# A change to a kernel

A Trainium2 kernel in raw Bass. Each change is traced through the code before it is run; then its result is given, and at the end why.

## The inputs

From the reference program:

~~~python
D_MODEL = 1024
BATCH = 1
SEQ = 2048
DEPTH = 1
DEC_BATCH = 8
DEC_SEQ = 8
PAST_LEN = 8192
PAGE_SIZE = 128
HEAD_DIM = 64
H_A = 8
Q_LORA = 384
KV_LORA = 256
QK_NOPE = 64
QK_ROPE = 32
V_HEAD = 64
H_B = 4
DILATED_PATTERNS = ((128, 1), (512, 4), (2048, 16))
WIN_MAX = 2048
ROT_DIM = HEAD_DIM // 4
H_C = 4
N_MEM = 256
MIX_A = H_A * V_HEAD
MIX_B = H_B * HEAD_DIM
MIX_C = H_C * HEAD_DIM
MIX_WIDTH = MIX_A + MIX_B + MIX_C
ROPE_THETA = 500000.0
EPS = 1e-6
Q_BLOCK = 128
ATT_SCALE = HEAD_DIM ** -0.5
MLA_SCALE = (QK_NOPE + QK_ROPE) ** -0.5
PROJ_SIZES = (Q_LORA, KV_LORA, QK_ROPE, MIX_B, MIX_B, MIX_B, MIX_C, MIX_WIDTH)
D_PROJ = sum(PROJ_SIZES)
SPLIT_POINTS = tuple(int(c) for c in np.cumsum(PROJ_SIZES)[:-1])
kernel_name = 'hymba_mla_dilated_memxattn_decode_step'
_drawn_inputs = setup_inputs
def setup_inputs(seed: int = 0) -> dict:
    key = jax.random.key(seed)
    ks = jax.random.split(key, 21)
    n_pages = PAST_LEN // PAGE_SIZE
    n_used = DEC_BATCH * n_pages
    n_pool = n_used + n_used // 4
    buf_len = min(WIN_MAX, PAST_LEN)
    def normal(k, shape, scale=1.0):
        return jax.random.normal(k, shape, jnp.float32) * scale
    def gain(k, n):
        return 1.0 + normal(k, (DEPTH, n), 0.01)
    page_table = jax.random.permutation(ks[5], n_pool)[:n_used].reshape(DEC_BATCH, n_pages).astype(jnp.int32)
    return {
        'x_prompt': normal(ks[0], (BATCH, SEQ, D_MODEL)),
        'x_sample': normal(ks[1], (DEC_BATCH, DEC_SEQ, D_MODEL)),
        'mem_prompt': normal(ks[2], (BATCH, N_MEM, D_MODEL)),
        'cache_ckv': normal(ks[3], (DEPTH, n_pool, PAGE_SIZE, KV_LORA)),
        'cache_krope': normal(ks[4], (DEPTH, n_pool, PAGE_SIZE, QK_ROPE)),
        'page_table': page_table,
        'cache_win_k': normal(ks[6], (DEPTH, DEC_BATCH, buf_len, H_B, HEAD_DIM)),
        'cache_win_v': normal(ks[7], (DEPTH, DEC_BATCH, buf_len, H_B, HEAD_DIM)),
        'cache_mem_k': normal(ks[8], (DEPTH, DEC_BATCH, N_MEM, H_C, HEAD_DIM)),
        'cache_mem_v': normal(ks[9], (DEPTH, DEC_BATCH, N_MEM, H_C, HEAD_DIM)),
        'norm_in': gain(ks[10], D_MODEL),
        'w_in': normal(ks[11], (DEPTH, D_MODEL, D_PROJ), D_MODEL ** -0.5),
        'q_a_norm': gain(ks[12], Q_LORA),
        'w_uq': normal(ks[13], (DEPTH, Q_LORA, H_A, QK_NOPE + QK_ROPE), Q_LORA ** -0.5),
        'kv_a_norm': gain(ks[14], KV_LORA),
        'w_uk': normal(ks[15], (DEPTH, KV_LORA, H_A, QK_NOPE), KV_LORA ** -0.5),
        'w_uv': normal(ks[16], (DEPTH, KV_LORA, H_A, V_HEAD), KV_LORA ** -0.5),
        'mem_norm': gain(ks[17], D_MODEL),
        'w_mem_kv': normal(ks[18], (DEPTH, D_MODEL, 2 * MIX_C), D_MODEL ** -0.5),
        'w_out': normal(ks[19], (DEPTH, MIX_WIDTH, D_MODEL), MIX_WIDTH ** -0.5),
        'norm_final': 1.0 + normal(ks[20], (D_MODEL,), 0.01),
    }
def setup_inputs(seed=0):
    import zlib
    import numpy as np
    out = dict(_drawn_inputs(seed))
    spreads = {}
    factors = {'cache_ckv': 7.248,
     'cache_krope': 8.0,
     'norm_in': 5.728,
     'q_a_norm': 8.0,
     'kv_a_norm': 5.792,
     'mem_norm': 5.769,
     'norm_final': 5.872}
    for name, (base, spread) in spreads.items():
        noise = np.random.default_rng([zlib.crc32(name.encode()), seed]).standard_normal(out[name].shape)
        drawn = base * np.exp(spread * noise) if base else spread * noise
        out[name] = jnp.asarray(drawn.astype(out[name].dtype))
    for name, factor in factors.items():
        out[name] = (out[name] * factor).astype(out[name].dtype)
    return out
~~~

## The kernel

This version passes the check below. Parts that the changes do not touch are left out, as marked.

~~~python
# ... lines 1 to 4 stand in the diff
F32 = mybir.dt.float32
F32R = mybir.dt.float32r
I32 = mybir.dt.int32
ALU = mybir.AluOpType
ACT = mybir.ActivationFunctionType
AXX = mybir.AxisListType.X
P = 128
D = 1024
DK = D // P
SEQ = 2048
NT_PROMPT = SEQ // P
DEC_B, DEC_T = 8, 8
# ... lines 17 to 19 left out
H_A, NOPE, ROPE, VH = 8, 64, 32, 64
QL, KVL = 384, 256
H_B, H_C, HD = 4, 4, 64
ROT = HD // 4
NMEM = 256
MIX_A = H_A * VH
# ... lines 26 to 29 left out
MLA_SCALE = (NOPE + ROPE) ** -0.5
NEG = -1e30
LOWEST = -3e38
CHUNKS = [(0, QL + ROPE), (QL + ROPE, KVL + 256), (QL + ROPE + KVL + 256, 512), (QL + ROPE + KVL + 256 + 512, 256)]
W_COLS = sum(n for _, n in CHUNKS)
NC = len(CHUNKS)
FB_CQ, FB_CKV, FB_QC, FB_KR, FB_QB, FB_KB, FB_N = 0, 3, 5, 7, 8, 10, 12
class Buffers:
# ... lines 38 to 40 left out
    def sb(self, name, shape, dt=F32):
        return self.stack.enter_context(self.nc.sbuf_tensor(f"{self.prefix}_{name}", shape, dt, side=self.side))
    def ps(self, name, shape):
        return self.stack.enter_context(self.nc.psum_tensor(f"{self.prefix}_{name}", shape, F32))
    def sem(self, name):
        self.sems.append(self.nc.alloc_semaphore(f"{self.prefix}_{name}"))
# ... lines 47 to 56 left out
def input_projection(nc, io, in_rms, mkT, mv):
    RAW = 3
    with ExitStack() as stack:
# ... lines 60 to 66 left out
        ident = b.sb("ident", [P, P])
# ... lines 68 to 70 left out
        rows = b.sb("rows", [P, 2, D])
# ... lines 72 to 112 left out
        def _(sp):
# ... lines 114 to 135 left out
            sp.dma_start(ident[:], io["ident"]).then_inc(consts, 16)
# ... lines 137 to 140 left out
            def store(n, u):
                sp.wait_ge(rope_done, n + 3)
                sp.wait_ge(act_evac, NC * n + 2 * NC)
                t = bass.ds(n * P, P)
                sp.dma_start(io["ckv_out"][t, :], ckv[:, u, :]).then_inc(stored, 16)
                sp.dma_start(io["kr_out"][t, :], kr[:, u, :]).then_inc(stored, 16)
                sp.dma_start(io["wk_out"][t, :].rearrange("t (h d) -> t h d", d=HD), qkb[:, u, H_B:, :]).then_inc(stored, 16)
                sp.dma_start(io["wv_out"][t, :], vb[:, u, :]).then_inc(stored, 16)
                sp.wait_ge(stored, n * 64 + 64)
                sp.sem_inc(staging_free, 1)
# ... lines 151 to 169 left out
        def _(pool):
            def store(n, u):
                t = bass.ds(n * P, P)
                dst = io["featT"].rearrange("(f p) t -> p f t", p=P)
                for g in range(3):
                    pool.wait_ge(tr_evac, n * 3 + g + 3)
                    if g == 1:
                        pool.dma_start(dst[:, 4:7, t], featT[:, g, 0:3, :]).then_inc(featT_stored, 16)
                        pool.dma_start(io["featT"][FB_KR * P:FB_KR * P + ROPE, t], featT[0:ROPE, g, 3, :]).then_inc(featT_stored, 16)
                    else:
                        pool.dma_start(dst[:, 4 * g:4 * g + 4, t], featT[:, g, :, :]).then_inc(featT_stored, 16)
                pool.wait_ge(featT_stored, n * 64 + 64)
                pool.sem_inc(featT_free, 3)
# ... lines 183 to 188 left out
        def _(act):
            act.sem_inc(rows_used, 2)
            act.sem_inc(act_evac, NC)
            def split(n, k, u):
                act.wait_ge(x_loaded[u], k * 32 + 32)
                act.wait_ge(proj_done, n * NC + NC)
                act.activation(x_hi[:, u, :, :], x_raw[:, u, :, :], ACT.Copy).then_inc(x_high, 1)
            def tile(n, k, u, last=False):
# ... lines 197 to 211 left out
                act.activation(kr_in[:, u, :], acc[:, 0, QL:QL + ROPE], ACT.Copy, scale=r[:, u, 0:1]).then_inc(act_evac, 1)
                act.wait_ge(dve_evac, n * 2 + 4)
                act.activation(qkb[:, u, 0:H_B, :], acc[:, 1, KVL:].rearrange("p (h d) -> p h d", d=HD), ACT.Copy, scale=r[:, u, 0:1]).then_inc(act_evac, 1)
                act.wait_ge(proj_done, n * NC + 2 * NC + 3)
                act.activation(qkb[:, u, H_B:, :], acc[:, 2, 0:256].rearrange("p (h d) -> p h d", d=HD), ACT.Copy, scale=r[:, u, 0:1])
                act.activation(vb[:, u, :], acc[:, 2, 256:512], ACT.Copy, scale=r[:, u, 0:1]).then_inc(act_evac, 1)
                act.wait_ge(proj_done, n * NC + 2 * NC + 4)
                act.activation(qc[:, u, :], acc[:, 3, 0:256], ACT.Copy, scale=r[:, u, 0:1]).then_inc(act_evac, 1)
            act.wait_ge(gained, 16)
            for k in range(DK):
                act.wait_ge(w_loaded[k % RAW], 16 * (k // RAW + 1))
                act.activation(w_hi[:, k, :], w_raw[:, k % RAW, :], ACT.Copy, scale=gain[:, k:k + 1]).then_inc(w_high, 1)
                if k == 0:
                    act.wait_ge(x_first, 16)
                    act.activation(x_hi[:, 0, :, :], x_raw[:, 0, :, :], ACT.Copy).then_inc(x_high, 1)
# ... lines 227 to 238 left out
            for t in range(MT):
                act.wait_ge(mem_projected, t + 1)
                act.activation(mem_kv[:, t, :], mem_acc[:, t, :], ACT.Copy, scale=mem_r[:, t:t + 1]).then_inc(mem_kept, 1)
            act.wait_ge(mem_kept, MT)
            act.activation(mv[:], mem_kv[:, :, 256:512], ACT.Copy).then_inc(mem_kept, 1)
        @block.vector
        def _(dve):
# ... lines 246 to 252 left out
            def tile(n, u, last=False):
# ... lines 254 to 263 left out
                dve.tensor_scalar(v[:, u, 1:3], v[:, u, 1:3], EPS, None, ALU.add).then_inc(v_done, 1)
# ... lines 265 to 289 left out
                dve.tensor_tensor(y2, bt[:, 2, :, :], bt[:, 3, :, :], ALU.add).then_inc(rope_done, 1)
# ... lines 291 to 314 left out
            dve.tensor_scalar(mem_v[:], mem_ss[:], 1.0 / D, EPS, ALU.mult, ALU.add).then_inc(mem_mean, 1)
# ... lines 316 to 321 left out
        def _(pe):
# ... lines 323 to 334 left out
            def transposes(n, u):
# ... lines 336 to 338 left out
                groups = [[cq[:, u, 0:P], cq[:, u, P:2 * P], cq[:, u, 2 * P:], ckv[:, u, 0:P]],
# ... lines 340 to 385 left out
class Host:
    CH, CW = 512, 256
# ... lines 388 to 391 left out
        self.ident = self.buf[:, self.RAW:]
# ... lines 393 to 397 left out
class LatentWeights:
    CH = 512
# ... lines 400 to 415 left out
def prompt_windows_and_memory(nc, io, mkT, mv, ahead):
    REC = 256 + 2 * H_B
    NBUF, PART = 4, SEQ // 4
    with ExitStack() as stack:
# ... lines 420 to 425 left out
        ident = b.sb("ident", [P, P])
# ... lines 427 to 429 left out
        probs = b.sb("probs", [P, 2, H_B, 2 * P])
# ... lines 431 to 441 left out
        outT = b.sb("outT", [P, 2, 2, P])
        scores = b.ps("scores", [P, 2, 2, H_B // 2, 2 * P])
        turned = b.ps("turned", [P, 2, H_B, 2, HD])
        outs = b.ps("outs", [P, 4, P])
        back = b.ps("back", [P, 512])
# ... lines 447 to 449 left out
        turned_done, turned_act, turned_dve, out_done, out_kept, back_done, result_done, dropped, part_done = (
# ... lines 451 to 487 left out
        def strided(buf, seg, w, i, q, back, n):
            if seg == "d16":
                return buf[:, :, :].rearrange("p h (m r) -> p h r m", r=16)[:, :, bass.ds(w, 1), :].rearrange("p h o m -> p h (o m)")
            if seg == "d4":
                lo = (q - back) * P
# ... lines 493 to 501 left out
        def _(sp):
# ... lines 503 to 521 left out
            def slot(w, i, q, s, seg, stages, first):
                if 0 in stages and seg != "mem":
# ... lines 524 to 526 left out
                    for j in range(n):
                        at = 2 - n + j
# ... lines 529 to 563 left out
        def _(pool):
# ... lines 565 to 614 left out
            def stage(w, i, q, s, seg, first):
# ... lines 616 to 619 left out
                src = xT if seg == "mem" else qT
# ... lines 621 to 629 left out
        def _(pe):
            pe.wait_ge(consts, 16)
            def slot(w, i, q, s, seg, stages, first):
# ... lines 633 to 643 left out
                if 2 in stages:
# ... lines 645 to 652 left out
                    for g in range(2):
                        for j in range(2 - n, 2):
                            for h in (2 * g, 2 * g + 1):
                                val = mv[:, j, h * HD:(h + 1) * HD] if seg == "mem" else v_tile[:, qv, j, h * HD:(h + 1) * HD]
# ... lines 657 to 711 left out
        def _(dve):
# ... lines 713 to 716 left out
            def slot(w, i, q, s, seg, stages, first):
                base = s * NT_PROMPT
                if 0 in stages:
# ... lines 720 to 728 left out
                    add = zeros if seg == "mem" else mask
# ... lines 730 to 777 left out
        rows = H_A * DEC_T
# ... lines 779 to 784 left out
class PromptState:
    CH = 512
    def __init__(self, b):
        self.val = b.sb("val", [P, NT_PROMPT, H_A, VH])
# ... lines 789 to 793 left out
def prompt_latent_projections(nc, io, prompt, sample, ahead, host):
    CH = 512
    NCK = SEQ // CH
    OUTS_V, OUTS_K, OUTS_Q = 4, 4, 6
    PER = OUTS_V + OUTS_K + OUTS_Q
    Q_ORDER = (0, 4, 1, 5, 2, 3)
    SWAP_HALVES = list(range(ROPE // 2, ROPE)) + list(range(ROPE // 2))
    BANKS = 7
# ... lines 802 to 804 left out
    Q = H_A * DEC_T
    by_head = lambda ap: ap.rearrange("p s (h t) -> p h s t", t=DEC_T)
    QK, KK = QL // P, KVL // P
    with ExitStack() as stack:
# ... lines 809 to 815 left out
        val, q_nope, q_rope, k_nope = prompt.val, prompt.q_nope, prompt.q_rope, prompt.k_nope
# ... lines 817 to 830 left out
        ident = b.sb("ident", [P, P])
# ... lines 832 to 867 left out
        def _(sp):
# ... lines 869 to 880 left out
            for c in range(NCK):
# ... lines 882 to 884 left out
                if c == 0:
# ... lines 886 to 891 left out
                    sp.dma_start(ident[:], io["ident"]).then_inc(new_loaded, 16)
# ... lines 893 to 899 left out
                if c == NCK - 1:
# ... lines 901 to 905 left out
                    sp.dma_start(host.qn_raw[:, 0, :], io["mla_qn"][0:P, 0:host.CW]).then_inc(host.first_loaded, 16)
                    sp.dma_start(host.qr_raw[:, 0, :], io["mla_qr"][0:P, 0:host.CW]).then_inc(host.first_loaded, 16)
# ... lines 908 to 1012 left out
        def _(act):
            def split_ckv(c):
                act.wait_ge(ckv_loaded, 16 * c + 16)
                act.wait_ge(projected, (c - 1) * PER + OUTS_V + OUTS_K)
                act.activation(ckv_hi[:], ckv_raw[:], ACT.Copy).then_inc(ckv_high, 1)
            def split_cq(c):
# ... lines 1019 to 1021 left out
                act.activation(cq_hi[:], cq_raw[:], ACT.Copy).then_inc(cq_high, 1)
            def side_step(what, k):
                if what == "query":
                    act.wait_ge(queried, 1)
                    act.activation(nope[:].rearrange("p h t -> p (h t)"), side[0:NOPE, :], ACT.Copy).then_inc(nope_kept, 1)
                elif what == "latent":
                    act.wait_ge(latent_done, k + 1)
                    act.activation(by_head(q_lat[:, k, :, :]), by_sample, ACT.Copy).then_inc(latent_kept, 1)
                elif what == "score":
                    act.wait_ge(new_link, 3)
                    act.activation(p_new[:], p_new[:], ACT.Exp, scale=MLA_SCALE).then_inc(new_exp, 1)
                elif what == "value":
                    act.wait_ge(new_valued, k + 1)
                    act.activation(acc_new[0:Q, 2 * k:2 * k + 2, :], side[0:Q, :].rearrange("q (s c) -> q s c", c=KVL), ACT.Copy).then_inc(value_kept, 1)
            split_cq(0)
            for c in range(NCK):
                for i in range(PER):
# ... lines 1039 to 1047 left out
                    src = acc[:, (c * PER + i) % BANKS, :]
                    if i < OUTS_V:
                        act.activation(val[:, c * 4 + i, :, :].rearrange("p h n -> p (h n)"), src, ACT.Copy).then_inc(act_kept, 1)
                    elif i < OUTS_V + OUTS_K:
                        if c:
                            act.wait_ge(k_stored, 16 * c)
                        act.activation(k_nope[:, i - OUTS_V, :], src, ACT.Copy).then_inc(act_kept, 1)
                    else:
                        if c:
                            act.wait_ge(qn_stored, 16 * c)
                        act.activation(q_nope[:, Q_ORDER[i - OUTS_V - OUTS_K], :], src, ACT.Copy).then_inc(act_kept, 1)
# ... lines 1059 to 1061 left out
        def _(dve):
# ... lines 1063 to 1071 left out
            def side_step(what, k):
                if what == "query":
# ... lines 1074 to 1080 left out
                    for r in range(4):
                        dve.tensor_tensor(by_head(q_rot[32 * r:32 * r + 32, r, :, :]), rot_a[64:96, :, :].rearrange("p h (s t) -> p h s t", t=DEC_T),
                                          rot_b[64:96, :, :].rearrange("p h (s t) -> p h s t", t=DEC_T), ALU.add).then_inc(q_rotated, 1)
                elif what == "score":
                    dve.wait_ge(new_scored, 1)
                    by_new = lambda ap: ap.rearrange("q (s o) -> q s o", o=1).broadcast_to([Q, DEC_B, DEC_T])
                    link(dve.tensor_tensor(p_new[:], side[0:Q, 0:NS].rearrange("q (s t) -> q s t", t=DEC_T),
                                           new_mask[:].rearrange("q (o t) -> q o t", o=1).broadcast_to([Q, DEC_B, DEC_T]), ALU.add), new_link, 1)
                    link(dve.tensor_reduce(top_new[:], p_new[:], AXX, ALU.max), new_link, 2)
                    dve.tensor_scalar(nb[0:Q, :, 0:1].rearrange("q s o -> q (s o)"), top_new[:], -MLA_SCALE, None, ALU.mult)
                    dve.tensor_tensor(p_new[:], p_new[:], by_new(top_new[:]), ALU.subtract).then_inc(new_link, 1)
                elif what == "turn":
                    dve.wait_ge(new_exp, 1)
                    dve.tensor_reduce(total[0:Q, :], p_new[:], AXX, ALU.add).then_inc(new_summed, 1)
# ... lines 1095 to 1098 left out
            for c in range(NCK):
                if c == NCK - 1:
# ... lines 1101 to 1103 left out
                    dve.tensor_scalar(sample.rows_of[:], pages[:].rearrange("p (g j) -> p g j", j=PG)[:, :, 0], float(PAGE // M_ROWS), lane16[:, 0:1], ALU.mult, ALU.add)
                cols = slice(c * CH, (c + 1) * CH)
                for i in range(PER):
# ... lines 1107 to 1115 left out
                    src = acc[:, (c * PER + i) % BANKS, :]
                    if i < OUTS_V:
                        dve.tensor_copy(val[:, c * 4 + i, :, :].rearrange("p h n -> p (h n)"), src).then_inc(dve_kept, 1)
                    elif i < OUTS_V + OUTS_K:
                        if c:
                            dve.wait_ge(k_stored, 16 * c)
                        dve.tensor_copy(k_nope[:, i - OUTS_V, :], src).then_inc(dve_kept, 1)
                    else:
# ... lines 1124 to 1128 left out
                        dve.stream_shuffle(swapped[:], src, SWAP_HALVES).then_inc(halves_swapped, 1)
                        dve.tensor_tensor(turned_cos[:], src, cos[:, cols], ALU.mult).then_inc(dve_kept, 1)
# ... lines 1131 to 1136 left out
                        dve.tensor_tensor(q_rope[:, u, :], turned_cos[:], turned_sin[:], ALU.add).then_inc(roped, 1)
                    if (c, i) in SIDE:
                        side_step(*SIDE[c, i])
def prompt_latent_attention(nc, io, prompt, sample, host):
    QB = 2
    CW = QB * P
    CH = 512
    NI = SEQ // CW
    UNITS = [(m, i) for m in range(H_A // 2) for i in (range(NI) if m % 2 == 0 else reversed(range(NI)))]
    NU = len(UNITS)
    def key_blocks(i, j):
        return QB * i + j + 1
    def width(u, j, c):
        return min(CH, key_blocks(UNITS[u][1], j) * P - c * CH)
    def chunks(i, j):
        return -(-key_blocks(i, j) * P // CH)
    STEPS_OF_SCORES = [(u, j, c) for u, (m, i) in enumerate(UNITS) for j in range(QB) for c in range(chunks(i, j))]
    SCORES = [(u, j, c, s) for u, j, c in STEPS_OF_SCORES for s in range(2)]
    PAIRS = [i + 1 for m, i in UNITS]
    first_of = {}
    for k, (u, j, c) in enumerate(STEPS_OF_SCORES):
        first_of.setdefault(u, k)
    unit_end = [first_of.get(u + 1, len(STEPS_OF_SCORES)) for u in range(NU)]
# ... lines 1160 to 1206 stand in the diff
    pair_at = {(u, p): sum(PAIRS[:u]) + p for u in range(NU) for p in range(PAIRS[u])}
    def turns_until(r):
        return sum(what == "turn" for what, u, p in ring[:r])
    def last_turn(u):
        return ring_at["turn", u, PAIRS[u] - 1]
    with ExitStack() as stack:
        b = Buffers(nc, stack, "mla")
        qn_raw, qr_raw, k_raw = host.qn_raw, host.qr_raw, host.k_raw
# ... lines 1215 to 1221 stand in the diff
        out = b.sb("out", [P, 2, QB, 2, VH])
        mask = b.sb("mask", [P, CH])
        zero = b.sb("zero", [P, 1])
        ident = host.ident
        NR = NU * QB * 2
        lowest = b.sb("lowest", [P, NR, SEQ // CH])
        bias = b.sb("bias", [P, NR])
        total = b.sb("total", [P, NR])
# ... lines 1230 to 1236 stand in the diff
        first_q_high, first_q_ready, first_k_high, first_k_ready = (
            b.sem(n) for n in ("first_q_high", "first_q_ready", "first_k_high", "first_k_ready"))
        scores_done, masked, biased, exp_done = (b.sem(n) for n in ("scores_done", "masked", "biased", "exp_done"))
        ring_done, turned_act, turned_dve, pv_done, out_kept, inverted = (
            b.sem(n) for n in ("ring_done", "turned_act", "turned_dve", "pv_done", "out_kept", "inverted"))
        stored = [b.sem(f"stored{i}") for i in range(2)]
        masks = b.sem("masks")
# ... lines 1244 to 1249 stand in the diff
                m, i = UNITS[u]
                cols = slice(i * CW, (i + 1) * CW)
                if u == 2:
                    sp.wait_ge(first_q_ready, 2)
                elif u > 2:
                    sp.wait_ge(q_ready, 2 * (u - 2))
                if u == 6:
                    sp.wait_ge(prompt.qn_stored, 16 * SEQ // CH)
                    sp.wait_ge(prompt.qr_last_stored, 64)
                sp.dma_start(qn_raw[:, u % 2, :], io["mla_qn"][m * P:(m + 1) * P, cols]).then_inc(q_loaded[u % 2], 16)
                sp.dma_start(qr_raw[:, u % 2, :], io["mla_qr"][m * P:(m + 1) * P, cols]).then_inc(q_loaded[u % 2], 16)
# ... lines 1261 to 1265 left out
            def load_k(m):
                if m == 1:
                    sp.wait_ge(first_k_ready, 4)
                else:
                    sp.wait_ge(k_ready, 4 * (m - 1))
                sp.dma_start(k_raw[:], io["mla_k"][m * P:(m + 1) * P, :]).then_inc(k_loaded, 16)
            def store(u):
                m, i = UNITS[u]
                sp.wait_ge(turned_dve, ring_at["back", u, 0] + 1)
                rows = io["mix"][i * CW:(i + 1) * CW, m * P:(m + 1) * P].rearrange("(j p) d -> p j d", p=P)
                sp.dma_start(rows, out[:, u % 2, :, :, :].rearrange("p j s d -> p j (s d)")).then_inc(stored[u % 2], 16)
            AFTER = 4
            sp.dma_start(mask[:], io["mla_mask"]).then_inc(masks, 16)
            sp.dma_start(ident, io["ident"]).then_inc(consts, 16)
            load_q(1)
            for c in range(1, SEQ // CH):
                load_first_k(c)
            for u in range(2, NU):
                load_q(u)
                if u % NI == 5 and u // NI + 1 < H_A // 2:
                    load_k(u // NI + 1)
                if u >= AFTER:
                    store(u - AFTER)
            for u in range(NU - AFTER, NU):
                store(u)
            for s in range(2):
                sp.wait_ge(stored[s], 16 * (NU // 2))
        @block.gpsimd
        def _(pool):
            pool.memset(zero[:], 0.0).then_inc(padded, 1)
            def split_q(u):
                pool.wait_ge(q_loaded[u % 2], 32 * (u // 2 + u % 2))
                if u >= 2:
                    pool.wait_ge(scores_done, 2 * unit_end[u - 2])
# ... lines 1300 to 1305 left out
            def split_k(m, c):
                pool.wait_ge(k_loaded, 16 * m)
                if m >= 2:
                    pool.wait_ge(scores_done, 2 * unit_end[NI * (m - 1) - 1])
# ... lines 1310 to 1314 left out
            for u in range(1, NU):
                split_q(u)
                if u % NI in (5, 6) and u // NI + 1 < H_A // 2:
                    for c in (0, 1) if u % NI == 5 else (2, 3):
                        split_k(u // NI + 1, c)
# ... lines 1320 to 1322 left out
            pool.wait_ge(k_ready, 4 * (H_A // 2 - 1))
            pool.indirect_dma_start(host.page, None, ckv_rows, rows).then_inc(host.page_loaded, 16)
            pool.wait_ge(q_ready, 2 * (NU - 1))
            pool.indirect_dma_start(host.page_kr, None, kr_rows, rows).then_inc(host.page_kr_loaded, 16)
        @block.tensor
        def _(pe):
            def score(k):
                u, j, c = STEPS_OF_SCORES[k]
                m, i = UNITS[u]
# ... lines 1332 to 1338 left out
                elif u % NI == 0:
# ... lines 1340 to 1345 left out
                for a, (lhs, rhs) in enumerate(parts):
                    for s in range(2):
                        at = 2 * k + s
                        if a == 0 and at >= 3:
                            pe.wait_ge(masked, at - 2)
                        rows = slice(64 * s, 64 * s + 64)
                        mm = pe.matmul(scores[:, at % 3, 0:n], lhs[rows, :], rhs[rows, :], start=a == 0, stop=a == len(parts) - 1)
# ... lines 1353 to 1358 left out
            def turn(u, p):
                i = UNITS[u][1]
                r = ring_at["turn", u, p]
                if r == 0:
                    pe.wait_ge(consts, 16)
                pe.wait_ge(exp_done, 2 * QB * (u + 1))
                slot_free(r)
                for kb in range(2):
                    at = 2 * p + kb
                    for w in range(2 * QB):
                        s, j = divmod(w, QB)
                        src = at
                        if at >= key_blocks(i, j):
                            if u:
                                continue
                            src = 0
# ... lines 1375 to 1394 stand in the diff
                r = ring_at["back", u, 0]
                pe.wait_ge(out_kept, u + 1)
                slot_free(r)
                for j in range(QB):
                    mm = pe.transpose(turned[:, r % 2, 0, j * P:(j + 1) * P], outT[:, u % 2, j * P:(j + 1) * P], ident)
                mm.then_inc(ring_done, 1)
            for what, a, p in STEPS:
                if what == "score":
                    score(a)
                elif what == "turn":
                    turn(a, p)
                elif what == "value":
                    value(a, p)
                else:
                    back(a)
        def kept_lanes(u, p, lane):
            g, r = pair_at[u, p], ring_at["turn", u, p]
# ... lines 1412 to 1414 left out
        def _(act):
            def cast_first_k(c):
                cols = slice(c * CH, (c + 1) * CH)
                act.wait_ge(first_k_loaded[c], 16 if c else 48)
                act.activation(k_hi[:, 0, cols], k_raw[:, cols], ACT.Copy).then_inc(first_k_high, 1)
            def exponentials(u, j, s):
                at, w = (u * QB + j) * 2 + s, s * QB + j
                if (u, j) in row_of_chunks:
# ... lines 1423 to 1429 stand in the diff
                act.wait_ge(ring_done, r + 1)
                if g == 0:
                    act.wait_ge(prompt.qn_stored, 16 * SEQ // CH)
                if g == 2:
                    act.wait_ge(prompt.k_stored, 16 * SEQ // CH)
                if g >= RING:
                    act.wait_ge(pv_done, g - RING + 1)
                dst, src = kept_lanes(u, p, 0)
                act.activation(dst, src, ACT.Copy).then_inc(turned_act, 1)
            def keep_out(u):
# ... lines 1440 to 1463 stand in the diff
        def _(dve):
            def split_first_k(c):
                cols = slice(c * CH, (c + 1) * CH)
                dve.wait_ge(first_k_high, c + 1)
                dve.tensor_tensor(k_lo[:, 0, cols], k_raw[:, cols], k_hi[:, 0, cols].bitcast(F32), ALU.subtract).then_inc(first_k_ready, 1)
            def keep_scores(n):
# ... lines 1470 to 1482 stand in the diff
                    dve.tensor_reduce(bias[:, at - 1:at + 1], lowest[:, at - 1:at + 1, 0:c + 1], AXX, ALU.min).then_inc(biased, 1)
            def keep_turned(u, p):
                g, r = pair_at[u, p], ring_at["turn", u, p]
                dve.wait_ge(ring_done, r + 1)
                if g == 0:
                    dve.wait_ge(prompt.qn_stored, 16 * SEQ // CH)
# ... lines 1489 to 1492 left out
                dst, src = kept_lanes(u, p, 1)
                dve.tensor_copy(dst, src).then_inc(turned_dve, 1)
            def finish(u):
                r, rows = ring_at["back", u, 0], slice(2 * QB * u, 2 * QB * (u + 1))
                dve.wait_ge(exp_done, 2 * QB * (u + 1))
                dve.reciprocal(inv[:, rows], total[:, rows]).then_inc(inverted, 1)
                dve.wait_ge(inverted, u + 1)
                dve.wait_ge(ring_done, r + 1)
                if u >= 2:
                    dve.wait_ge(stored[u % 2], 16 * (u // 2))
                dve.tensor_tensor(out[:, u % 2, :, :, :].rearrange("p j s d -> p (j s) d"),
                                  turned[:, r % 2, 0, 0:QB * P].rearrange("p (w d) -> p w d", d=VH),
                                  inv[:, rows].rearrange("p (w o) -> p w o", o=1).broadcast_to([P, 2 * QB, VH]), ALU.mult).then_inc(turned_dve, 1)
            dve.wait_ge(padded, 1)
            for n, (hi, lo, raw) in enumerate(((qn_hi, qn_lo, qn_raw), (qr_hi, qr_lo, qr_raw))):
# ... lines 1508 to 1510 left out
                dve.tensor_tensor(lo[:, 0, :], raw[:, 0, :], hi[:, 0, :].bitcast(F32), ALU.subtract).then_inc(first_q_ready, 1)
            dve.wait_ge(masks, 16)
            for what, a, p in STEPS:
                if what == "score":
                    u, j, c = STEPS_OF_SCORES[a]
# ... lines 1516 to 1519 left out
                elif what == "turn":
                    keep_turned(a, p)
                elif what == "back":
# ... lines 1523 to 1533 left out
        self.junk, self.y, self.rows = spare[:, D:], self.raw[0], self.pairs[1]
# ... lines 1535 to 1540 left out
def sample_attention(nc, io, sample, late, host):
# ... lines 1542 to 1544 left out
    Q = H_A * DEC_T
    W = H_B * DEC_T
    AHEAD = late.PAGES_AHEAD
    SPARSE, WIN_TILES, REST_TILES = 6, 8, 2
    REST = REST_TILES * P + DEC_T
    WAYS = WIN_TILES * P // 2 + REST
    ITEMS = []
    LAST = DEC_B - 1
    for s in range(DEC_B):
        if s == LAST:
            ITEMS.extend([("win", s, 0), ("rest", s, 1)])
        for g in range(NG):
            ITEMS.append(("past", s, g))
            if s < LAST and g == (5 if s == 0 else 2):
                ITEMS.append(("win", s, 0))
# ... lines 1560 to 1570 left out
    HALF = M // 2
    PG = GK // PAGE
    new = slice(SEQ, SEQ + NS)
    with ExitStack() as stack:
        b = Buffers(nc, stack, "dec")
        rows_of = sample.rows_of
        ident = host.ident
# ... lines 1578 to 1583 left out
        probs = b.sb("probs", [P, 2, HALF, P])
# ... lines 1585 to 1610 left out
        scores = b.ps("scores", [P, 2, 512])
        turned = b.ps("turned", [P, 4, 512])
        p_turned = b.ps("p_turned", [P, HALF, P])
        outs = b.ps("outs", [P, 512])
# ... lines 1615 to 1624 left out
        fin_link, fin_exp, extra_read, swapped, merged, lat_kept, out_done, out_kept = (
            b.sem(n) for n in ("fin_link", "fin_exp", "extra_read", "swapped", "merged", "lat_kept", "out_done", "out_kept"))
# ... lines 1627 to 1634 left out
        PAST_LINKS, WIN_LINKS = 9, 13
        K_LOADS, V_LOADS = (DEC_T + 2) * 16, (DEC_T + 3) * 16
        @block.sync
        def _(sp):
# ... lines 1639 to 1670 left out
            for h in range(2):
                sp.dma_start(ident2[h * Q:(h + 1) * Q, :], io["ident"][h * Q:(h + 1) * Q, h * Q:(h + 1) * Q]).then_inc(consts, 16)
                sp.dma_start(swap[h * Q:(h + 1) * Q, :], io["ident"][(1 - h) * Q:(2 - h) * Q, :]).then_inc(consts, 16)
# ... lines 1674 to 1683 left out
            sp.wait_ge(out_kept, 1)
# ... lines 1685 to 1732 left out
        def _(pe):
# ... lines 1734 to 1751 left out
            def score(n):
# ... lines 1753 to 1812 left out
            def value(n):
# ... lines 1814 to 1819 left out
                if kind == "rest":
# ... lines 1821 to 1823 left out
                    pe.matmul(outs[0:Q, 0:KVL], pT[0:DEC_T, u, 2, 0:Q], v_new[:, s % 2, :], start=False, stop=True).then_inc(pv_done, 1)
                    return
                values = v_rows[:, s % 2, :, :] if kind == "win" else slots[past_of(n) % AHEAD]
# ... lines 1827 to 1858 left out
        def _(act):
# ... lines 1860 to 1869 left out
            def exponentials(n):
                kind, s, g = ITEMS[n]
                u = n % 2
                act.wait_ge(biased, n + 1)
                if kind != "past":
                    row = probs[:, u, :, :].rearrange("p j k -> p (j k)")[:, 0:REST if kind == "rest" else 512]
                    act.activation(row, row, ACT.Exp, bias=nb_win[:, g, s:s + 1], scale=ATT_SCALE, accum_out=total_win[:, g, s:s + 1]).then_inc(exp_done, 1)
                    return
                l = past_of(n)
                act.activation(shrink[:, l:l + 1], nb[:, s, g:g + 1], ACT.Exp, bias=nb[:, s, g + 1:g + 2], scale=-1.0)
                if n >= 2:
                    act.wait_ge(p_done, n - 1)
                act.activation(probs[:, u, :, :].rearrange("p j k -> p (j k)"), scores[:, u, :], ACT.Exp, bias=nb[:, s, g + 1:g + 2],
                               scale=MLA_SCALE, accum_out=part[:, l:l + 1]).then_inc(exp_done, 1)
# ... lines 1884 to 1910 left out
        def _(dve):
# ... lines 1912 to 1927 left out
            def maxima(n):
# ... lines 1929 to 1931 left out
                if kind != "past":
                    if n >= 2:
                        dve.wait_ge(p_done, n - 1)
                    lo, hi = (0, 512) if kind == "win" else (512, WAYS)
# ... lines 1936 to 1973 left out
            def keep_latent(c, some, j):
                cols = slice(some[0] * DEC_T, (some[-1] + 1) * DEC_T)
                src = extra[:, c * P + j * Q:c * P + (j + len(some)) * Q].rearrange("p (s h t) -> p s h t", h=H_A, t=DEC_T)
# ... lines 1977 to 1983 left out
            def past_falls(some, across, k):
# ... lines 1985 to 1987 left out
                at = k * PAST_LINKS
# ... lines 1989 to 1991 left out
            def past_shares(some, across, k):
                at = k * PAST_LINKS
# ... lines 1994 to 2065 left out
def output_projection(nc, io, in_rms, late):
    with ExitStack() as stack:
# ... lines 2068 to 2072 left out
        ident = b.sb("ident", [P, P])
        x_raw, junk, out, rows = late.x, late.junk, late.y, late.rows
# ... lines 2075 to 2241 left out
        def _(pe):
# ... lines 2243 to 2253 left out
            def turn(n):
# ... lines 2255 to 2323 left out
def window_multiplicity():
    rows = [16 * (16 * g + p % 16) + p // 16 for g in range(6) for p in range(P)] + list(range(1536, WIN + DEC_T))
    mult = np.zeros((DEC_T, len(rows)), np.float32)
    at = {r: j for j, r in enumerate(rows)}
# ... lines 2328 to 2399 left out
~~~

## The check

Each version is built for the chip and then run in the instruction-level simulator with its race detector on. The run must end, and the outputs must be finite and agree with the reference within bounds. A version can fail by a data race, a semaphore race, a deadlock, NaN or inf, wrong values, a read of memory that it has not written, or a refusal by the build. The simulator fills memory that was never written with NaN and refuses most reads of bytes that still belong to an earlier tile.

## Change 1, to the kernel above

~~~diff
--- before.py
+++ after.py
@@ -1,4 +1,5 @@
 from contextlib import ExitStack
+import math
 import numpy as np
 import concourse.bass as bass
 from concourse import mybir
@@ -1160,47 +1161,53 @@
     score_at = {entry: n for n, entry in enumerate(SCORES)}
     rows_of_chunks = [(u, j) for u, (m, i) in enumerate(UNITS) for j in range(QB) if chunks(i, j) > 1]
     row_of_chunks = {row: n for n, row in enumerate(rows_of_chunks)}
-    def groups(u):
-        return -(-PAIRS[u] // 2)
-    GROUPS = [(u, list(range(2 * g, min(2 * g + 2, PAIRS[u])))) for u in range(NU) for g in range(groups(u))]
-    slots_of = [sum(2 * groups(v) for v in range(u)) for u in range(NU + 1)]
-    SCORED_AHEAD = 2
-    def scored_by(t):
-        for u in range(NU):
-            end = slots_of[u] - SCORED_AHEAD
-            if t < end:
-                begin = slots_of[u - 1] - SCORED_AHEAD
-                return unit_end[u] - (unit_end[u] - first_of[u]) * (end - t) // (end - begin)
-        return len(STEPS_OF_SCORES)
+    ALL_PAIRS = [(u, p) for u in range(NU) for p in range(PAIRS[u])]
+    GROUPS = [ALL_PAIRS[n:n + 2] for n in range(0, len(ALL_PAIRS), 2)]
+    group_of = {pair: n for n, both in enumerate(GROUPS) for pair in both}
+    ROWS, RING_COLS = 2 * QB, 4 * QB * SEQ
+    row_width = [key_blocks(i, QB - 1) * P for m, i in UNITS]
+    row_base, freed_by, held, at = [], [], {}, 0
+    for u in range(NU):
+        size = ROWS * row_width[u]
+        if at + size > RING_COLS:
+            at = 0
+        over = [v for v, (lo, hi) in held.items() if lo < at + size and at < hi]
+        row_base.append(at)
+        freed_by.append(max(over) if over else None)
+        held = {v: span for v, span in held.items() if v not in over}
+        held[u] = (at, at + size)
+        at += size
+    RATE, LEAD = 2.3, 2.0
+    def scored_by(n):
+        ends = [unit_end[u] - RATE * max(0, group_of[u, 0] - LEAD - n) for u in range(NU)]
+        return max(0, math.ceil(max(ends)))
+    PLACES = {0: "ttbvv", 1: "ttsbvv", 2: "ttsbvvs", 3: "ttsbvsvs"}
     def order():
-        k = 0
-        def scores_until(end):
-            nonlocal k
+        k, backs = scored_by(-1), []
+        for at in range(k):
+            yield ("score", at, 0)
+        for n in range(len(GROUPS) + 1):
+            turns = list(GROUPS[n]) if n < len(GROUPS) else []
+            values = list(GROUPS[n - 1]) if n else []
+            end = max(k, min(scored_by(n), len(STEPS_OF_SCORES)))
+            for what in PLACES.get(end - k, "tstsbvsvs"):
+                if what == "t" and turns:
+                    yield ("turn", *turns.pop(0))
+                elif what == "s" and k < end:
+                    yield ("score", k, 0)
+                    k += 1
+                elif what == "b":
+                    yield from (("back", u, 0) for u in backs)
+                    backs = []
+                elif what == "v" and values:
+                    u, p = values.pop(0)
+                    yield ("value", u, p)
+                    if p == PAIRS[u] - 1:
+                        backs.append(u)
             while k < end:
                 yield ("score", k, 0)
                 k += 1
-        def values_of(group):
-            u, both = group
-            for a in both:
-                yield ("value", u, a)
-        yield from scores_until(scored_by(0))
-        back = None
-        for n, (u, both) in enumerate(GROUPS):
-            for a in both:
-                yield ("turn", u, a)
-            yield from scores_until(scored_by(2 * n + 1))
-            if back is not None:
-                yield ("back", back, 0)
-                back = None
-            if n:
-                yield from values_of(GROUPS[n - 1])
-                if GROUPS[n - 1][0] != u:
-                    back = GROUPS[n - 1][0]
-            yield from scores_until(scored_by(2 * n + 2))
-        if back is not None:
-            yield ("back", back, 0)
-        yield from values_of(GROUPS[-1])
-        yield ("back", NU - 1, 0)
+        yield from (("back", u, 0) for u in backs)
     STEPS = list(order())
     ring = [(what, u, p) for what, u, p in STEPS if what in ("turn", "back")]
     ring_at = {s: r for r, s in enumerate(ring)}
@@ -1215,7 +1222,7 @@
         qn_hi, qn_lo, qr_hi, qr_lo = (b.sb(n, [P, 2, CW], F32R) for n in ("qn_hi", "qn_lo", "qr_hi", "qr_lo"))
         k_hi, k_lo = (b.sb(n, [P, 2, SEQ], F32R) for n in ("k_hi", "k_lo"))
         val, kr_parts = prompt.val, prompt.kr_parts
-        probs = b.sb("probs", [P, 2, 2 * QB, SEQ])
+        probs = b.sb("probs", [P, RING_COLS])
         turned_into = [half[:].rearrange("p (a b) t -> p a b t", a=2)[:, a, :, :] for half in (prompt.q_nope, prompt.k_nope) for a in range(2)]
         RING = len(turned_into)
         outT = b.sb("outT", [P, 2, CW])
@@ -1230,7 +1237,7 @@
         inv = b.sb("inv", [P, NR])
         scores = b.ps("scores", [P, 3, CH])
         turned = b.ps("turned", [P, 2, 2, CH])
-        outs = b.ps("outs", [P, CH])
+        outs = b.ps("outs", [P, 2, CW])
         consts, k_loaded, q_loaded0, q_loaded1 = (b.sem(n) for n in ("consts", "k_loaded", "q_loaded0", "q_loaded1"))
         q_loaded = (q_loaded0, q_loaded1)
         q_high, q_ready, k_high, k_ready, padded = (b.sem(n) for n in ("q_high", "q_ready", "k_high", "k_ready", "padded"))
@@ -1244,6 +1251,9 @@
         first_k_loaded = [host.first_loaded] + [b.sem(f"first_k_loaded{c}") for c in range(1, 4)]
         block = stack.enter_context(nc.Block())
         CHUNK_BEHIND = {1: 1, 2: 2, 4: 3}
+        def row_of(u, w, lo, n):
+            first = row_base[u] + w * row_width[u] + lo
+            return probs[:, first:first + n]
         @block.sync
         def _(sp):
             def load_q(u):
@@ -1375,20 +1385,20 @@
                         for lane in range(2):
                             rows = slice(64 * lane, 64 * lane + 64)
                             mm = pe.transpose(turned[:, r % 2, lane, (kb * 2 * QB + w) * 64:(kb * 2 * QB + w + 1) * 64],
-                                              probs[rows, u % 2, w, src * P:(src + 1) * P], ident[rows, rows])
+                                              row_of(u, w, src * P, P)[rows, :], ident[rows, rows])
                 mm.then_inc(ring_done, 1)
             def value(u, p):
                 m, i = UNITS[u]
                 g, r = pair_at[u, p], ring_at["turn", u, p]
                 pe.wait_ge(turned_act, turns_until(r + 1))
                 pe.wait_ge(turned_dve, r + 1)
-                if p == 0 and u:
-                    pe.wait_ge(out_kept, u)
+                if p == 0 and u >= 2:
+                    pe.wait_ge(out_kept, u - 1)
                 for kb in range(2):
                     at = 2 * p + kb
                     q0 = max(0, at - QB * i) * P
                     for s in range(2):
-                        mm = pe.matmul(outs[64 * s:64 * s + 64, q0:CW], val[:, at, 2 * m + s, :],
+                        mm = pe.matmul(outs[64 * s:64 * s + 64, u % 2, q0:CW], val[:, at, 2 * m + s, :],
                                        turned_into[g % RING][:, kb, s * CW + q0:(s + 1) * CW], start=at == 0, stop=at == 2 * PAIRS[u] - 1)
                 mm.then_inc(pv_done, 1)
             def back(u):
@@ -1423,7 +1433,7 @@
                     act.wait_ge(biased, row_of_chunks[u, j] + 1)
                 else:
                     act.wait_ge(masked, score_at[u, j, 0, s] + 1)
-                row = probs[:, u % 2, w, 0:key_blocks(UNITS[u][1], j) * P]
+                row = row_of(u, w, 0, key_blocks(UNITS[u][1], j) * P)
                 act.activation(row, row, ACT.Exp, bias=bias[:, at:at + 1], scale=-1.0, accum_out=total[:, at:at + 1]).then_inc(exp_done, 1)
             def keep_turned(u, p):
                 g, r = pair_at[u, p], ring_at["turn", u, p]
@@ -1440,24 +1450,27 @@
                 act.wait_ge(pv_done, pair_at[u, PAIRS[u] - 1] + 1)
                 if u >= 2:
                     act.wait_ge(ring_done, ring_at["back", u - 2, 0] + 1)
-                act.activation(outT[:, u % 2, :], outs[:, 0:CW], ACT.Copy).then_inc(out_kept, 1)
+                act.activation(outT[:, u % 2, :], outs[:, u % 2, :], ACT.Copy).then_inc(out_kept, 1)
             act.wait_ge(host.first_loaded, 48)
             act.activation(qn_hi[:, 0, :], qn_raw[:, 0, :], ACT.Copy).then_inc(first_q_high, 1)
             cast_first_k(0)
             act.activation(qr_hi[:, 0, :], qr_raw[:, 0, :], ACT.Copy).then_inc(first_q_high, 1)
+            waiting = []
             for what, a, p in STEPS:
                 if what == "score":
                     u, j, c = STEPS_OF_SCORES[a]
                     if j == 0 and c == 0 and u in CHUNK_BEHIND:
                         cast_first_k(CHUNK_BEHIND[u])
-                    for s in range(2):
-                        if c == 0 and (u or j):
-                            exponentials(*((u, j - 1, s) if j else (u - 1, QB - 1, s)))
-                    if a == len(STEPS_OF_SCORES) - 1:
-                        for s in range(2):
-                            exponentials(u, j, s)
+                    if waiting:
+                        exponentials(*waiting.pop(0))
+                    if c == chunks(UNITS[u][1], j) - 1:
+                        waiting.extend([(u, j, 0), (u, j, 1)])
                 elif what == "turn":
+                    while waiting and waiting[0][0] <= a:
+                        exponentials(*waiting.pop(0))
                     keep_turned(a, p)
+                    if waiting:
+                        exponentials(*waiting.pop(0))
                 elif what == "value" and p == PAIRS[a] - 1:
                     keep_out(a)
         @block.vector
@@ -1470,13 +1483,13 @@
                 u, j, c, s = SCORES[n]
                 i = UNITS[u][1]
                 at, w, wide = (u * QB + j) * 2 + s, s * QB + j, width(u, j, c)
-                if j == 0 and c == 0 and s == 0 and u >= 2:
-                    dve.wait_ge(ring_done, last_turn(u - 2) + 1)
+                if j == 0 and c == 0 and s == 0 and freed_by[u] is not None:
+                    dve.wait_ge(ring_done, last_turn(freed_by[u]) + 1)
                 dve.wait_ge(scores_done, n + 1)
                 last = c == chunks(i, j) - 1
                 add = mask[:, CH - wide:] if last else zero[:].broadcast_to([P, CH])
                 low = bias[:, at:at + 1] if chunks(i, j) == 1 else lowest[:, at, c:c + 1]
-                dve.tensor_tensor_reduce(probs[:, u % 2, w, c * CH:c * CH + wide], scores[:, n % 3, 0:wide], add, -MLA_SCALE, -LOWEST,
+                dve.tensor_tensor_reduce(row_of(u, w, c * CH, wide), scores[:, n % 3, 0:wide], add, -MLA_SCALE, -LOWEST,
                                          ALU.add, ALU.min, low).then_inc(masked, 1)
                 if last and c and s:
                     dve.wait_ge(masked, n + 1)
~~~

### Trace

1. The diff, hunk by hunk.
- `import math`: used by `math.ceil`.
- Schedule hunk: `GROUPS` now pairs consecutive (u, p) across units. New are `row_base`, `freed_by`, `RING_COLS`, `scored_by` with `RATE, LEAD = 2.3, 2.0`, and `PLACES`. `order()` gives a new `STEPS`, hence a new `ring`.
- `probs` becomes `[P, RING_COLS]`.
- `outs` becomes `[P, 2, CW]`.
- `row_of` addresses `probs` by `row_base`.
- PE transpose reads `row_of(...)[rows, :]`; `value` writes `outs[..., u % 2, ...]` and waits `out_kept, u - 1`.
- ACT: exponentials use `row_of`, `keep_out` reads `outs[:, u % 2, :]`, and a `waiting` queue moves the exponentials.
- DVE: the wait before a unit's first score becomes `ring_done, last_turn(freed_by[u]) + 1`, and the write goes to `row_of`.

2. Sizes. `RING_COLS` = 4·2·2048 = 16384 fp32, and the old `probs` had 2·4·2048 = 16384, so SBUF does not grow. `outs` is 2·256 = 512 fp32, exactly one 2 KiB bank, as before. No space fault is here.

3. Allocation by hand. `row_width` is 256(i+1), so size is 1024(i+1) columns.
- u0: 0–1024. u1: 1024–3072. u2: 3072–6144. u3: 6144–10240. u4: 10240–15360. All have `freed_by` None.
- u5, size 6144: 15360+6144 exceeds 16384, so `at = 0`, span 0–6144. It overlaps u0, u1, u2, so `freed_by[5] = 2`.
- u6, size 7168: span 6144–13312. It overlaps u3 and u4 (10240 < 13312), so `freed_by[6] = 4`.
- u7, size 8192: 13312+8192 wraps to 0–8192 and overlaps u5 and u6, so `freed_by[7] = 6`.
- u8, size 8192: span 8192–16384. u6 was dropped from `held`, so None. Is u6's data overwritten? No: the DVE queue is in order and u7's wait on u6 stands before u8's writes.

The address side is consistent. What remains is whether `STEPS` lets those waits be met.

4. Counts for the schedule. `chunks` gives score steps per unit: u0 2, u1 2, u2 4, u3 4, u4 6, u5 6, u6 8, u7 8, u8 8. So `unit_end` is 2, 4, 8, 12, 18, 24, 32, 40, 48, and `first_of[6]` = 24. First pairs of u0..u8 stand at 0, 1, 3, 6, 10, 15, 21, 28, 36, so the first groups are 0, 0, 1, 3, 5, 7, 10, 14, 18. u4's pairs are 10..14; its last turn (4, 4) is pair 14, in group 7.

5. Early trips. `scored_by(-1)`: u0 gives 2, u1 gives 4, u2 (distance 1−2+1 = 0) gives 8, u3 (distance 2) gives 12−4.6 = 7.4, u4 (4) gives 8.8, u5 (6) gives 10.2, u6 (9) gives 11.3, u7 (13) gives 10.1, u8 (17) gives 8.9. The maximum is about 11.3, so 12 steps go first. All are in u0–u3, whose `freed_by` is None, so nothing blocks on a slot.

6. Unit 5 with `freed_by` 2. u2's last turn is pair 5, in group 2, emitted at n = 2. `scored_by(2)`: u4 (distance 1) 15.7; u5 (3) 17.1; u6 (6) 18.2; u7 (10) 17.0. The ceiling is 19, so step 18, u5's first, is the last score of n = 2. Both turns of group 2 come at the front of each `PLACES` string that can apply; before, `scored_by(1)` is at most 15.9, so 16, and end−k = 3 selects "ttsbvsvs". The turns precede step 18, so u5's wait is satisfiable.

7. Unit 6 with `freed_by` 4. Question: are two or more of its score steps emitted before turn (4, 4) at n = 7?
- `scored_by(4)`: u5 (distance 1) 21.7; u6 (4) 22.8; u7 (8) 21.6; u8 (12) 20.4. End is 23.
- `scored_by(5)`: u5 24; u6 (3) 32−6.9 = 25.1; u7 (7) 23.9; u8 (11) 22.7. End is 26.

So iteration n = 5 has end−k = 3, "ttsbvsvs", and emits score steps 23, 24 and 25. Steps 24 and 25 belong to u6. The turns at n = 5 are group 5, pairs 10 and 11: (4, 0) and (4, 1). Turns (4, 2), (4, 3) come at n = 6 and (4, 4) at n = 7, all after step 25.

8. PE at step 25. In `score(k)`, `at = 2 * k + s`, with `if a == 0 and at >= 3: pe.wait_ge(masked, at - 2)`. For k = 25, s = 0: at = 50, `masked` ≥ 48, which scores 0..47 (through u5) supply. For s = 1: at = 51, `masked` ≥ 49. The 49th increment is that of score n = 48, `SCORES[48]` = (6, 0, 0, 0).

9. DVE at n = 48. Here `j == 0 and c == 0 and s == 0 and freed_by[u] is not None` holds, so the queue executes `dve.wait_ge(ring_done, last_turn(freed_by[u]) + 1)` with `freed_by[6]` = 4, before the `tensor_tensor_reduce` that increments `masked`. `last_turn(4)` is the ring index of ("turn", 4, 4). `ring_done` rises by one per turn or back on PE. PE, at step 25, has issued only turns for pairs 0..11 and the backs so far, so the count is short by at least turns 12, 13 and 14.

10. Can anything break this? PE runs its list in order and stays at the wait of step 25, so turn (4, 4) is never issued. `masked` is incremented only after the DVE wait in the printed lines; the DVE dispatch lines around 1516–1519 are left out, but however they call `keep_scores`, the 49th mask lies behind this wait. ACT raises neither `masked` nor `ring_done` in the printed code. The cycle is PE waits DVE, DVE waits PE, independent of timing.

11. The old schedule for contrast: waits went to `last_turn(u - 2)` and `SCORED_AHEAD = 2` slots kept a unit's scores mostly inside the preceding unit's turns. The new lead of two groups at 2.3 steps per group starts u6 while u4 is still being turned. u7 (`freed_by` 6, scored fully by n = 12, while (6, 6) turns at n = 13) would meet the same obstacle.

12. Remaining places. `outs` halves: `value` for u waits `out_kept` ≥ u−1, meaning unit u−2's `keep_out` is done, which protects the same half. PE writing one half while ACT copies the other half touches the same bank and quadrants; the Trainium skill's PSUM page says two engines in one bank × quadrant at once is a collision, and that `start` clears bits over the whole bank and quadrant. With `value(u, 0)` no longer ordered after `keep_out(u-1)`, that overlap is possible by timing. Unit u−1's accumulation ends before unit u's first start on PE, so the bit clearing harms nothing.

The first such value after a unit's end comes early (unit 1 after unit 0), before step 25, so a conflict could be reported first. It depends on timing and on whether disjoint columns are flagged; the cycle is certain.

13. Weighing: the PE/DVE cycle at score step 25 is met on every schedule, while the shared `outs` bank is a possible earlier report. The forecast is a deadlock, with `masked` stuck at 48 and `ring_done` short of `last_turn(4) + 1`.

Verdict before the run: it deadlocks (chance of passing: 3 in 100).

### Result

The version failed with a data race.

~~~text
PsumBankConflict: PSUM bank conflict (core 0): Activation READ(mla_outs) and the earlier PE WRITE(mla_outs) both use PSUM bank 7, partitions 0-31, and nothing orders them: the earlier instruction is PE instruction #4229 and engine Activation is only synchronized with PE instructions through #4226.
Prior Instruction I-6543 :  PE Matmult out=[dt.float32@mla_outs_set+256:[[512, 64], [1, 256]]] in=[dt.float32@prompt_q_nope_set+1536:[[2048, 128], [1, 256]], dt.float32@prompt_val_set+512:[[8192, 128], [1, 64]]] start_tensor_calc=False stop_tensor_calc=False tile_size=(128, 64) tile_position=(0, 0) 
Current Instruction I-11993 : ACT Activation wait:S[mla_pv_done]>=1 out=[dt.float32@mla_outT_set:[[512, 128], [1, 256]]] in=[dt.float32@mla_outs_set:[[512, 128], [1, 256]], 0, 1, 0] func=ActivationFunctionType.Copy  update:S[mla_out_kept]++1
~~~

## Trying a fix

Step 12 names this fault: ACT's keep_out reads columns 0-255 of mla_outs while PE writes from 256, both bank 7, nothing later than PE #4226 synchronized. Restoring `out_kept >= u` orders them; steps 7-10's cycle needs schedule gates, as do the loads behind `store`.

~~~diff
--- before.py
+++ after.py
@@ -1185,4 +1185,9 @@
     def order():
         k, backs = scored_by(-1), []
+        spent = backed = 0
+        def ready():
+            u = STEPS_OF_SCORES[k][0]
+            v = freed_by[u]
+            return backed >= u - 4 and (v is None or spent >= sum(PAIRS[:v + 1]))
         for at in range(k):
             yield ("score", at, 0)
@@ -1194,9 +1199,11 @@
                 if what == "t" and turns:
                     yield ("turn", *turns.pop(0))
-                elif what == "s" and k < end:
+                    spent += 1
+                elif what == "s" and k < end and ready():
                     yield ("score", k, 0)
                     k += 1
                 elif what == "b":
                     yield from (("back", u, 0) for u in backs)
+                    backed += len(backs)
                     backs = []
                 elif what == "v" and values:
@@ -1205,5 +1212,5 @@
                     if p == PAIRS[u] - 1:
                         backs.append(u)
-            while k < end:
+            while k < end and ready():
                 yield ("score", k, 0)
                 k += 1
@@ -1393,6 +1400,6 @@
                 pe.wait_ge(turned_act, turns_until(r + 1))
                 pe.wait_ge(turned_dve, r + 1)
-                if p == 0 and u >= 2:
-                    pe.wait_ge(out_kept, u - 1)
+                if p == 0 and u:
+                    pe.wait_ge(out_kept, u)
                 for kb in range(2):
                     at = 2 * p + kb
~~~

The wait orders each `keep_out` before the next unit's PE write. Scores now follow the last turn of `freed_by` and `back(u - 5)`, whose `store` precedes `load_q(u)`. Two tight cases still fit: unit 7's scores follow pair 27 in group 13 and precede group 14; unit 18's follow `back(13)` at n = 36, before group 37. Left-out waits and memory reuse remain the main risk. Chance of passing: 80 in 100.

The patched version passed the check.

The pass confirms that the order the message found missing is now supplied; the patched version was not run on a chip. `out_kept >= u` cures the fault, giving up the overlap of `value(u, 0)` with `keep_out(u - 1)`, so the halves of `outs` gain nothing. No run tested either `ready` term alone. The `backed` term rests on a guess that `score` waits for `q_ready` in left-out lines.

## Why change 1 failed

The deciding rule is the Trainium skill's PSUM page: two engines must be ordered by bank and quadrant, disjoint columns included. `[P, 2, CW]` separates columns, not banks. Before the change, `if p == 0 and u: pe.wait_ge(out_kept, u)` made each unit wait for the copy of the previous one; the relaxed wait gives unit 1 none.

The page measured TensorE writes against ScalarE reads as `PSUM_COLLISION`, with wrong data for colliding reads, so a chip is exposed whenever the two overlap. That overlap was not run.

The trace in hindsight. Step 12 found the right pair, then discounted it: "It depends on timing and on whether disjoint columns are flagged". The PSUM page answers the columns. Timing does not clear it for a detector that asks what orders two accesses: `value(1, 0)` waits only on `turned_act` and `turned_dve`, and ACT's `keep_turned(1, 0)` stands before `keep_out(0)`, so neither wait covers the copy.

Step 13 then ranked a cycle at n = 5 above a conflict at n = 1.

The recount supports that cycle as a second fault by the printed code, but the race stopped the run first. In the patched version `spent >= sum(PAIRS[:v + 1])` withholds unit 6's scores until turn (4, 4) is issued.

To carry over. When an accumulator is split into two halves and a wait is relaxed by one unit, check whether the halves share a PSUM bank and a 32-partition quadrant of it. If they do, look for an order between every PE write and the other engine's read, from the first unit on, and place that conflict in the run before ranking it below a later deadlock.
